# A change to a kernel

A Trainium2 kernel in Tile. Each change is traced through the code before it is run; then its result is given, and at the end why.

## The inputs

From the reference program:

~~~python
D_MODEL = 1024
BATCH = 1
SEQ = 256
DEPTH = 2
PL_DIM = 256
EPS = 1e-6
A_WIDTH = 512
A_GROUPS = 8
CONV_W = 3
SB_HEADS = 8
SB_HEAD_DIM = 64
SB_WIDTH = SB_HEADS * SB_HEAD_DIM
Q_BLOCK = 128
IN_EVEN = 3 * A_WIDTH + 3 * SB_WIDTH
MIX_EVEN = A_WIDTH + SB_WIDTH
C_WIDTH = 2048
C_GROUPS = 8
C_GROUP_DIM = C_WIDTH // C_GROUPS
CHUNK = 128
N_GROUPS = 4
EXP_PER_GROUP = 8
N_EXPERTS = N_GROUPS * EXP_PER_GROUP
TOP_K = 2
D_EXPERT = 256
N_EVEN = (DEPTH + 1) // 2
N_ODD = DEPTH // 2
kernel_name = "hybrid_conv_stickbreak_gmlp_hmoe"
_drawn_inputs = setup_inputs
def setup_inputs(seed: int = 0) -> dict:
    key = jax.random.key(seed)
    ks = jax.random.split(key, 24)
    D = D_MODEL
    return {
        "x": _nrm(ks[0], (BATCH, SEQ, D), 1.0),
        "p": _nrm(ks[1], (DEPTH, BATCH, SEQ, PL_DIM), 1.0),
        "norm_mix": _gain(ks[2], (DEPTH, D)),
        "norm_ffn": _gain(ks[3], (DEPTH, D)),
        "norm_pl": _gain(ks[4], (DEPTH, D)),
        "final_norm": _gain(ks[5], (D,)),
        "w_in_even": _nrm(ks[6], (N_EVEN, D, IN_EVEN), D ** -0.5),
        "conv_w_even": _nrm(ks[7], (N_EVEN, CONV_W, A_WIDTH), CONV_W ** -0.5),
        "w_out_even": _nrm(ks[8], (N_EVEN, MIX_EVEN, D), MIX_EVEN ** -0.5),
        "w_in_odd": _nrm(ks[9], (N_ODD, D, 2 * C_WIDTH), D ** -0.5),
        "g_v_odd": _gain(ks[10], (N_ODD, C_WIDTH)),
        "w_s_odd": _nrm(ks[11], (N_ODD, C_GROUPS, CHUNK, CHUNK), CHUNK ** -0.5),
        "b_s_odd": 1.0 + _nrm(ks[12], (N_ODD, C_GROUPS, CHUNK), 0.02),
        "w_out_odd": _nrm(ks[13], (N_ODD, C_WIDTH, D), C_WIDTH ** -0.5),
        "router_c": _nrm(ks[14], (DEPTH, D, N_GROUPS), D ** -0.5),
        "router_c_b": _nrm(ks[15], (DEPTH, N_GROUPS), 0.01),
        "router_f": _nrm(ks[16], (DEPTH, D, N_EXPERTS), D ** -0.5),
        "router_f_b": _nrm(ks[17], (DEPTH, N_EXPERTS), 0.01),
        "moe_w1": _nrm(ks[18], (DEPTH, N_EXPERTS, D, D_EXPERT), D ** -0.5),
        "moe_w3": _nrm(ks[19], (DEPTH, N_EXPERTS, D, D_EXPERT), D ** -0.5),
        "moe_w2": _nrm(ks[20], (DEPTH, N_EXPERTS, D_EXPERT, D), D_EXPERT ** -0.5),
        "w_pe": _nrm(ks[21], (DEPTH, PL_DIM, D), PL_DIM ** -0.5),
        "w_pg": _nrm(ks[22], (DEPTH, D, D), D ** -0.5),
    }
def setup_inputs(seed=0):
    import zlib
    import numpy as np
    out = dict(_drawn_inputs(seed))
    spreads = {}
    factors = {'norm_pl': 34.405,
     'final_norm': 7.271,
     'g_v_odd': 25.588,
     'b_s_odd': 17.959,
     'router_c_b': 24.66,
     'router_f_b': 3.669}
    for name, (base, spread) in spreads.items():
        noise = np.random.default_rng([zlib.crc32(name.encode()), seed]).standard_normal(out[name].shape)
        drawn = base * np.exp(spread * noise) if base else spread * noise
        out[name] = __import__('jax').numpy.asarray(drawn.astype(out[name].dtype))
    for name, factor in factors.items():
        out[name] = (out[name] * factor).astype(out[name].dtype)
    return out
~~~

## The kernel

This version passes the check below. Parts that the changes do not touch are left out, as marked.

~~~python
from contextlib import ExitStack
import concourse.bass as bass
import concourse.tile as tile
from concourse import mybir
from concourse.bass import ds
F32 = mybir.dt.float32
F32R = mybir.dt.float32r
BF16 = mybir.dt.bfloat16
I32 = mybir.dt.int32
AF = mybir.ActivationFunctionType
ALU = mybir.AluOpType
AX = mybir.AxisListType
P = 128
T = 256
D = 1024
KD = 8
EPS = 1e-6
NG = 4
EPG = 8
NQ = 8
CAP = 32
NE = 32
DE = 256
# ... lines 24 to 32 stand in the diff
AHEAD = 2
OVER_AT = 5
REST_AT = 3
WARM = 28
GAP_WARM = 40
PE_AT = 4
ALIGN = 64
FFN_C, PL_C, MIX_C, NCOL = 28, 44, 60, 68
EVEN_ENG = "aadaad"
def body(tc, x, p, norm_mix, norm_ffn, norm_pl, final_norm,
# ... lines 43 to 49 left out
    cp = ctx.enter_context(tc.tile_pool(name="cp", bufs=1))
    rawp = ctx.enter_context(tc.tile_pool(name="rawp", bufs=BUFS))
    ap_ = ctx.enter_context(tc.tile_pool(name="actp", bufs=2))
    sp_ = ctx.enter_context(tc.tile_pool(name="smallp", bufs=2))
    pp = ctx.enter_context(tc.tile_pool(name="pp", bufs=2, space=bass.MemoryType.PSUM))
    def f(a):
        return a.bitcast(F32)
    def psum(name, tag="mm", dt=F32):
        n = 1024 if tag == "y" else 512
        return pp.tile([P, n], dt, name=name, tag=tag)
    def big(name, shape, dt=F32):
        return rawp.tile(shape, dt, name=name, tag="raw")
    act_tag = {"rbc": "ST", "rows": "ST", "grows": "ST", "jp": "S"}
    def carve(name, *widths):
        t, o, views = big(name, [P, 2048]), 0, []
        for w in widths:
            views.append(t[:, o:o + w])
            o += w
        return views
    def act(name, shape, dt=F32):
        return ap_.tile(shape, dt, name=name, tag=act_tag.get(name, name),
                        bufs=1 if name == "junk" else 2)
    pairs = ("gts", "ss", "rstd", "msq")
    def small(name, shape, dt=F32):
        return sp_.tile(shape, dt, name=name, tag=name, bufs=2 if name in pairs else 1)
    loads, units = [], []
    pos = {"load": 0, "split": 0, "take": 0, "hold": HOLD[0]}
    raws = {}
    done = {}
    def add_unit(srcs, eng="a", pieces=None, col=None):
        loads.append(srcs)
        width = sum(src.shape[1] * src.shape[2] for src, _ in srcs)
        units.append((width, eng, pieces or max(MIX_PIECES, len(srcs)), col))
    def emit_loads():
        while (pos["load"] < len(loads)
               and len(raws) + 2 * len(done) + 1 + SPARE + pos["hold"] <= BUFS):
            i = pos["load"]
            raw = rawp.tile([P, 2048], F32, name="raw", tag="raw")
            for src, o in loads[i]:
                a, b = src.shape[1], src.shape[2]
                nc.sync.dma_start(raw[:, o:o + a * b].rearrange("p (a b) -> p a b", b=b), src)
            raws[i] = raw
            pos["load"] += 1
    def split_pieces(i, apart=False):
        width, eng, pieces, col = units[i]
        wh = rawp.tile([P, 2048], F32R, name="wh", tag="raw")
        wl = rawp.tile([P, 2048], F32R, name="wl", tag="raw")
        raw = raws.pop(i)
        done[i] = (wh, wl)
        def hi(j):
            c = slice(j * width // pieces, (j + 1) * width // pieces)
            if col is not None:
                nc.scalar.activation(wh[:, c], raw[:, c], AF.Copy, scale=cols[:, col + j:col + j + 1])
            elif eng == "a":
                nc.scalar.copy(wh[:, c], raw[:, c])
            else:
                nc.vector.tensor_copy(wh[:, c], raw[:, c])
        def lo(j):
            c = slice(j * width // pieces, (j + 1) * width // pieces)
            if col is not None:
                nc.vector.scalar_tensor_tensor(wl[:, c], raw[:, c], cols[:, col + j:col + j + 1],
                                               f(wh[:, c]), op0=ALU.mult, op1=ALU.subtract)
            else:
                nc.vector.tensor_tensor(wl[:, c], raw[:, c], f(wh[:, c]), op=ALU.subtract)
# ... lines 114 to 119 left out
    def ahead(n=None, between=None):
        while pos["split"] < min(pos["take"] + (AHEAD if n is None else n), len(units)):
            if units[pos["split"]][1] is None:
                pos["split"] += 1
                continue
            for i, pc in enumerate(split_pieces(pos["split"])):
# ... lines 126 to 129 left out
            pos["split"] += 1
            emit_loads()
        if between is not None:
            between()
    def take(b, defer=False, keep=False):
        i = pos["take"]
        ahead(1 if defer else AHEAD + 1)
        pos["take"] += 1
        if not keep:
            for j in [j for j in done if j < i]:
                done.pop(j)
            emit_loads()
        return [w[:, 0:units[i][0]].rearrange("p (a b) -> p a b", b=b) for w in done[i]]
    def take_raw(n, b):
        first = pos["take"]
        pos["take"] += n
        pos["split"] = max(pos["split"], pos["take"])
# ... lines 147 to 149 left out
    def drop_raw(first, n):
        for i in range(first, first + n):
            raws.pop(i)
        emit_loads()
    def col_chunk(w, c0, parts=1, **kw):
        v = w[:, c0:c0 + 256].rearrange("(k p) n -> p k n", p=P)
        n = KD // parts
# ... lines 157 to 167 left out
    def moe_units(li):
# ... lines 169 to 171 left out
        for q in range(NQ):
            four(moe_w1, q, KD)
# ... lines 174 to 177 left out
            four(moe_w3, q, KD)
# ... lines 179 to 212 left out
    h = cp.tile([P, 2, D], F32, name="h")
    grows = act("grows", [8, P])
    rows = act("rows", [NCOL, P])
    nc.sync.dma_start(h[:, 0], x[0, 0:P, :])
    nc.sync.dma_start(grows, norm_mix[0].rearrange("(j c) -> j c", c=P))
    nc.sync.dma_start(h[:, 1], x[0, P:T, :])
    emit_loads()
    ones_b = cp.tile([P, P], BF16, name="ones_b")
    nc.vector.memset(ones_b, 1.0)
    mhalf = cp.tile([P, 2], F32, name="mhalf")
    nc.vector.memset(mhalf, -0.5)
    pone = small("pone", [P, 1])
    nc.vector.memset(pone, 1.0)
    nc.gpsimd.tensor_tensor(pone, pone, mhalf[:, 0:1], op=ALU.pow)
    jp = act("jp", [P, P])
    nc.gpsimd.iota(jp, pattern=[[1, P]], base=0, channel_multiplier=-1,
                   allow_small_or_imprecise_dtypes=True)
    ident = cp.tile([P, P], F32, name="ident")
    nc.vector.tensor_scalar(ident, jp, 0.0, None, op0=ALU.is_equal)
    ident_b = cp.tile([P, P], BF16, name="ident_b")
    nc.vector.tensor_copy(ident_b, ident)
    negmask = cp.tile([P, P], BF16, name="negmask")
    nc.vector.tensor_scalar(negmask, jp, 0.0, NEG, op0=ALU.is_le, op1=ALU.mult)
    negtri = cp.tile([P, P], F32R, name="negtri")
    nc.vector.tensor_scalar(negtri, jp, 0.0, -1.0, op0=ALU.is_le, op1=ALU.mult)
    negones = cp.tile([P, P], F32R, name="negones")
    nc.vector.tensor_scalar(negones, jp, 0.0, -1.0, op0=ALU.mult, op1=ALU.add)
    upper_b = cp.tile([P, P], BF16, name="upper_b")
    nc.vector.tensor_scalar(upper_b, jp, 0.0, None, op0=ALU.is_gt)
    causal = cp.tile([P, P], F32, name="causal")
    nc.vector.tensor_scalar(causal, jp, 0.0, None, op0=ALU.is_ge)
    slots = cp.tile([P, CAP], F32, name="slots")
    nc.gpsimd.iota(slots, pattern=[[1, CAP]], base=-1000, channel_multiplier=0,
                   allow_small_or_imprecise_dtypes=True)
    own = cp.tile([P, 2, EPG], F32, name="own")
    nc.gpsimd.iota(own, pattern=[[-4 * CAP, 2], [CAP, EPG]], base=0, channel_multiplier=-1,
                   allow_small_or_imprecise_dtypes=True)
    low = small("low", [P, 2, EPG])
    nc.vector.tensor_scalar(low, own, float(-CAP), None, op0=ALU.is_gt)
    nc.vector.scalar_tensor_tensor(own, own, 0.0, low, op0=ALU.is_le, op1=ALU.mult)
    thr = cp.tile([P, 8, 8], F32, name="thr")
# ... lines 254 to 256 left out
    for c0, g in ((FFN_C, norm_ffn), (PL_C, norm_pl), (MIX_C, norm_mix[1:2, :])):
        n = 8 * g.shape[0]
        nc.gpsimd.dma_start(rows[c0:c0 + n, :], g.rearrange("l (j c) -> (l j) c", c=P))
    gffn = cp.tile([P, 2, KD], F32, name="gffn")
    nc.gpsimd.dma_start(gffn, norm_ffn.rearrange("l (p k) -> p l k", k=KD))
    cp.tile([P, ALIGN // 4], F32, name="pad")
    nc.gpsimd.dma_start(rows[0:12, :], conv_w_even[0].rearrange("i (j c) -> (i j) c", c=P))
    nc.gpsimd.dma_start(rows[12:28, :], g_v_odd[0].rearrange("(j c) -> j c", c=P))
    gcols = cp.tile([P, 8], F32, name="gcols")
    cols = cp.tile([P, NCOL], F32, name="cols")
    conv_c, gv_c = 0, 12
    def make_cols(dst, src, n, warm=0):
        tpc = psum("tpc", "tp")
        for _ in range(warm):
            nc.tensor.matmul(tpc[:, 128:256], ones_b, ones_b, start=True, stop=True)
        nc.tensor.transpose(tpc[:, 0:n], src, ident[0:n, 0:n])
        nc.vector.tensor_copy(dst, tpc[:, 0:n])
    def router_operands(li):
        wr = cp.tile([P, KD, 36], F32, name=f"wr{li}", tag="wr")
        nc.gpsimd.dma_start(wr[:, :, 0:NG], router_c[li].rearrange("(k p) n -> p k n", p=P))
        nc.gpsimd.dma_start(wr[:, :, NG:36], router_f[li].rearrange("(k p) n -> p k n", p=P))
        br = cp.tile([P, 36], F32, name=f"br{li}", tag="br", bufs=2)
# ... lines 279 to 281 left out
    class Norm:
        def __init__(self):
            self.ss = small("ss", [P, 2, 2])
            self.r = None
        def square(self, tt, n):
            c = slice(n * 512, (n + 1) * 512)
            junk = act("junk", [P, 512], BF16)
            nc.scalar.activation(junk, h[:, tt, c], AF.Square, scale=1.0 / 32.0,
                                 accum_out=self.ss[:, tt, n:n + 1])
        def rstd(self, tts=(0, 1)):
            if self.r is None:
                self.r = small("rstd", [P, 2])
            s = slice(tts[0], tts[-1] + 1)
            rstd_of(self.r[:, s], self.ss[:, s, 0], self.ss[:, s, 1])
            return self.r
        def rows(self):
            ps = psum("rb", "tp")
            for tt in range(2):
                nc.tensor.transpose(ps[:, tt * P:(tt + 1) * P],
                                    self.r[:, tt:tt + 1].to_broadcast([P, P]), ident)
            rb = act("rbc", [P, T])
            nc.vector.tensor_copy(rb, ps[:, 0:T])
            return rb
    def rstd_of(r, a, b):
        e = small("msq", [P, 2])[:, 0:a.shape[1]]
        nc.vector.scalar_tensor_tensor(e, a, EPS, b, op0=ALU.add, op1=ALU.add)
        nc.gpsimd.tensor_tensor(r, e, mhalf[:, 0:a.shape[1]], op=ALU.pow)
    def turned(tt, n):
        tp = psum("tp", "tp")
        for j in range(4):
            k = 4 * n + j
            nc.tensor.transpose(tp[:, j * P:(j + 1) * P], h[:, tt, k * P:(k + 1) * P], ident)
        return tp.rearrange("p (k t) -> p k t", t=P)
    def turn(tt, n, hi, lo, col=None):
        tv = turned(tt, n)
        dh = hi[:, 4 * n:4 * n + 4, tt * P:(tt + 1) * P]
        if col is not None:
            xt = big("xt", [P, 4, P])
            g = cols[:, col + 4 * n:col + 4 * n + 4].unsqueeze(2).to_broadcast([P, 4, P])
# ... lines 321 to 327 left out
    def proj_cols(xH, xL, first=False):
# ... lines 329 to 331 left out
        for c in range(2):
            s = slice(c * P, (c + 1) * P)
            o = ps[:, c * T:(c + 1) * T]
            seqs.append([[(o, w[:, k, s], xx[:, k, :]) for k in range(KD)]
                         for w, xx in ((wh, xH), (wh, xL), (wl, xH))])
        if first:
            seq = [m for i in range(3) for k in range(KD) for m in (seqs[0][i][k], seqs[1][i][k])]
        else:
            seq = [m for c in range(2) for i in range(3) for m in seqs[c][i]]
        for i, (o, w, xx) in enumerate(seq):
            st = i == 0 or (not first and i == 3 * KD)
            nc.tensor.matmul(o, w, xx, start=st, stop=True if first else i % (3 * KD) == 3 * KD - 1,
                             skip_group_check=first)
        return ps.rearrange("p (c t) -> p c t", t=T)
    def proj_rows(xH, xL, tag="mm", hook=None, mid=None):
        pss = [psum("pr", tag)[:, 0:512] for _ in range(2)]
# ... lines 348 to 356 left out
    def rows_part(ps, xH, xL, wh, wl, i, tt, c, between=None):
# ... lines 358 to 360 left out
    def out_acc(ps, ys, first, last, after=None, more=0):
        ahead(1 if last else AHEAD + 1 + more)
        wh, wl = take(D, True)
        for n in range(2):
            c = slice(n * 512, (n + 1) * 512)
            for tt in range(2):
                s = slice(tt * P, (tt + 1) * P)
                mm3(ps[tt][:, c], [(yH[:, s], yL[:, s]) for yH, yL in ys],
# ... lines 369 to 371 left out
    def add_h(ps, tt, n):
        c = slice(n * 512, (n + 1) * 512)
        nc.vector.tensor_tensor(h[:, tt, c], h[:, tt, c], ps, op=ALU.add)
# ... lines 375 to 377 left out
    def permuted(xc, tt):
        nc.scalar.copy(xc[:, tt], h[:, tt, :].rearrange("t (p k) -> t k p", k=KD))
    def finish_mixer(li, ops, ys, nxt, wr):
        pos["hold"] = MOE_HOLD[0]
        g = cols[:, FFN_C + 8 * li:FFN_C + 8 * li + 8].unsqueeze(2).to_broadcast([P, KD, 36])
        nc.vector.tensor_tensor(wr, wr, g, op=ALU.mult)
        hT = big("hT", [P, KD, T])
        lps = psum("lps", "mm")
        def logits(tt, n):
            for k in range(4 * n, 4 * n + 4):
                nc.tensor.matmul(lps[:, tt * 64:tt * 64 + 36], hT[:, k, tt * P:(tt + 1) * P],
                                 wr[:, k, :], start=(tt == 0 and k == 0), stop=True,
                                 skip_group_check=True)
        def after(tt, n):
            add_h(ops[tt][:, n * 512:(n + 1) * 512], tt, n)
            if n == 0 or tt == 0:
                nxt.square(tt, n)
            if (tt, n) == (0, 1):
                turn_plain(0, 0, hT)
# ... lines 397 to 402 stand in the diff
        nxt.rstd()
        logits(0, 0)
        turn_plain(1, 1, hT)
        xc = big("xc", [P, 2, KD, P])
        for tt in range(2):
            permuted(xc, tt)
# ... lines 409 to 412 left out
        for _ in range(GAP_WARM):
            nc.tensor.matmul(wps[:, 0:P], ones_b, ones_b, start=True, stop=True)
        return lps, xc
    def bt(a):
        return a.unsqueeze(1).to_broadcast([P, 2, T])
    def even_mixer(norm, late_loads):
        xH = big("xTH", [P, KD, T], F32R)
        xL = big("xTL", [P, KD, T], F32R)
        nc.scalar.activation(small("warm", [P, 1]), mhalf[:, 0:1], AF.Square)
        make_cols(gcols, grows, 8, WARM)
        xps = [psum("xps", t)[:, 0:512].rearrange("p (k a t) -> p k a t", a=2, t=P)
               for t in ("y", "y", "tp", "tp")]
        for tt in range(2):
            for k in range(KD):
                nc.tensor.transpose(xps[k // 2][:, k % 2, tt, :], h[:, tt, k * P:(k + 1) * P],
                                    ident)
        first = split_pieces(0, apart=True)
        pos["split"] = 1
        def view(a):
            return a.rearrange("p (a t) -> p a t", t=P)
        for n in range(2):
            norm.square(0, n)
        for k in range(KD):
# ... lines 436 to 453 stand in the diff
        make_cols(cols, rows, NCOL)
        rb = norm.rows()
        nc.vector.scalar_tensor_tensor(qk[:, 0, 0:2, :], ps, 0.125, bt(rb), op0=ALU.mult,
                                       op1=ALU.mult)
        ps = proj_cols(xH, xL)
        nc.vector.scalar_tensor_tensor(qk[:, 0, 2:4, :], ps, 0.125, bt(rb), op0=ALU.mult,
                                       op1=ALU.mult)
        rb2 = act("rbc", [P, T])
        nc.vector.tensor_tensor(rb2, rb, rb, op=ALU.mult)
        for i in range(2):
            ps = proj_cols(xH, xL)
# ... lines 465 to 471 stand in the diff
        yL = big("yL", [P, 8, T], F32R)
        zs, sps, xs = {}, {}, {}
        def att_z(hp):
            z = pp.tile([P, 2, 512], F32, name="z", tag="y")
            rows = [slice(i * 64, (i + 1) * 64) for i in range(2)]
            for i, rr in enumerate(rows):
                nc.tensor.matmul(z[:, i, 0:256], qk[rr, 1, hp, 0:P], qk[rr, 0, hp, :], start=True,
                                 stop=True)
            for i, rr in enumerate(rows):
                nc.tensor.matmul(z[:, i, 256:384], qk[rr, 1, hp, P:T], qk[rr, 0, hp, P:T],
                                 start=False, stop=True, skip_group_check=True)
            for i in range(2):
                for c in (0, 256):
                    nc.tensor.matmul(z[:, i, c:c + P], ident_b, negmask, start=False, stop=True,
                                     skip_group_check=True)
            zs[hp] = z
        def att_soft(hps):
            att = big("att", [P, 2, 2, 384])
            for i, hp in enumerate(hps):
                sps[hp] = att[:, i]
                nc.scalar.activation(sps[hp], zs[hp][:, :, 0:384], AF.Abs)
            ahead(3)
            for hp in hps:
                nc.scalar.activation(sps[hp], sps[hp], AF.Exp, scale=-1.0)
            for hp in hps:
                nc.scalar.activation(sps[hp], sps[hp], AF.Ln, bias=1.0)
            for hp in hps:
                nc.vector.scalar_tensor_tensor(sps[hp], zs[hp][:, :, 0:384], 0.0, sps[hp],
                                               op0=ALU.max, op1=ALU.add)
                x = rawp.tile([P, 2048], F32R, name="spx", tag="raw")
                xs[hp] = [x[:, j * 768:j * 768 + 768].rearrange("p (i t) -> p i t", i=2)
                          for j in range(2)]
                nc.scalar.copy(xs[hp][0], sps[hp])
                nc.vector.tensor_tensor(xs[hp][1], sps[hp], f(xs[hp][0]), op=ALU.subtract)
        def att_sum(hp):
            z = zs[hp]
            for i in range(2):
                for x in xs[hp]:
                    nc.tensor.matmul(z[:, i, 0:384], negtri, x[:, i], start=False, stop=True,
                                     skip_group_check=True)
                for x in xs[hp]:
                    nc.tensor.matmul(z[:, i, 128:256], negones, x[:, i, 256:384], start=False,
                                     stop=True, skip_group_check=True)
            nc.scalar.activation(sps[hp], z[:, :, 0:384], AF.Exp)
        def att_av(hp):
            aT = sps[hp]
            yb = psum("yb", "tp")[:, 0:T]
            for tt, c in ((0, slice(0, T)), (1, slice(P, T))):
                for i in range(2):
                    vs = slice(hp * P + i * 64, hp * P + (i + 1) * 64)
                    nc.tensor.matmul(yb[i * 64:(i + 1) * 64, c], v[:, tt, vs],
                                     aT[:, i, c.start + 128 * tt:c.stop + 128 * tt],
# ... lines 524 to 543 stand in the diff
            nc.vector.tensor_tensor(acc, bps, acc, op=ALU.mult)
            nc.scalar.copy(yH[:, 2 * i:2 * i + 2, :], acc)
            nc.vector.tensor_tensor(yL[:, 2 * i:2 * i + 2, :], acc, f(yH[:, 2 * i:2 * i + 2, :]),
                                    op=ALU.subtract)
        for i in range(2):
# ... lines 549 to 562 stand in the diff
            conv_out(bps, acc, i)
        pos["hold"] = HOLD[1]
        ops = [psum("ops", "y") for _ in range(2)]
        nxt = Norm()
        for i, kt in enumerate(EVEN_ORDER):
            ys = [(yH[:, kt + j, :], yL[:, kt + j, :]) for j in range(2)]
            if i < 3:
                out_acc(ops, ys, i == 0, False, more=i == 2)
            if i == 3:
                lps, xc = finish_mixer(0, ops, ys, nxt, late["r"][0])
# ... lines 573 to 578 stand in the diff
            pss = proj_rows(xH, xL, ("mm", "y")[b % 2], hook=hook if b == 0 else None)
            if b == 0:
                r = norm.rstd()
            if b == 1:
                rb = norm.rows()
            if b == 2:
                make_w_sT()
            for tt in range(2):
                nc.scalar.activation(v[tt][:, b, :], pss[tt], AF.Gelu_apprx_tanh,
                                     scale=r[:, tt:tt + 1])
                sq = act("junk", [P, 512], BF16)
# ... lines 590 to 598 stand in the diff
        ss = small("ssv", [P, 2, 2])
        nc.vector.tensor_tensor(ss, ssp[:, :, 0:2], ssp[:, :, 2:4], op=ALU.add)
        rv = small("rv", [P, 2])
        rstd_of(rv, ss[:, :, 0], ss[:, :, 1])
        wms = big("wms", [P, 2, 8, P])
        for c in range(2):
            nc.vector.tensor_scalar(wms[:, c], w_sT, rv[:, c:c + 1], None, op0=ALU.mult)
        def gate(i, u):
            u, gt = u
            gps = psum("gps", "tp").rearrange("p (j t) -> p j t", t=T)
            for j in range(2):
                dt = 2 * i + j
                for c in range(2):
                    vs = slice((dt % 4) * P, (dt % 4) * P + P)
                    nc.tensor.matmul(gps[:, j, c * P:(c + 1) * P], v[c][:, dt // 4, vs],
                                     wms[:, c, i, :], start=True, stop=True)
            for j in range(2):
                dt = 2 * i + j
                bb = b_bc[:, i, :].unsqueeze(1).to_broadcast([P, 2, P])
                nc.vector.scalar_tensor_tensor(
                    gt[:, j, :].rearrange("p (c t) -> p c t", t=P),
# ... lines 620 to 633 stand in the diff
        for i in range(8):
            ys_next = gate(i + 1, u) if i < 7 else None
            if i < 7:
                out_acc(ops, ys, i == 0, False, more=i == 6)
# ... lines 638 to 646 stand in the diff
    def turn_p(ptok):
        pHL = big("pHL", [P, 2, 2, T], F32R)
        pH, pL = pHL[:, 0], pHL[:, 1]
        for tt in range(2):
            tp = psum("tp", "tp")
            for k in range(2):
                nc.tensor.transpose(tp[:, k * P:(k + 1) * P], ptok[:, tt, k::2], ident)
# ... lines 654 to 663 left out
        mm3(ps, [(pH[:, j, s], pL[:, j, s]) for j in range(2)],
            [(wh[:, j, n * 512:(n + 1) * 512], wl[:, j, n * 512:(n + 1) * 512])
             for j in range(2)], True, True)
        nc.scalar.copy(pe[:, tt, n * 512:(n + 1) * 512], ps)
    def moe(li, norm, lps, xc, br):
        r = norm.r
        lg = small("lg", [P, 2, 36])
        def bc(a, n):
            return a.unsqueeze(2).to_broadcast([P, 2, n])
        def rank_in(vals, n, tagp):
            d = small(tagp + "d", [P, 2, n, n])
            nc.vector.tensor_tensor(d, vals.unsqueeze(2).to_broadcast([P, 2, n, n]),
                                    vals.unsqueeze(3).to_broadcast([P, 2, n, n]), op=ALU.subtract)
            nc.vector.tensor_tensor(d, d, thr[:, 0:n, 0:n].unsqueeze(1).to_broadcast([P, 2, n, n]),
                                    op=ALU.is_gt)
            rk = small(tagp + "r", [P, 2, n])
            nc.vector.tensor_reduce(rk, d, axis=AX.X, op=ALU.add)
            return rk
# ... lines 682 to 687 stand in the diff
                                           br, op0=ALU.mult, op1=ALU.add)
        lc = lg[:, :, 0:NG]
        G = small("G", [P, 2, NG])
        nc.vector.tensor_scalar(G, rank_in(lc, NG, "c"), 0.5, None, op0=ALU.is_lt)
        pr = small("pr", [P, 2, NG, EPG])
        nc.vector.tensor_tensor(pr, lg[:, :, NG:36].rearrange("p a (g e) -> p a g e", e=EPG),
                                G.unsqueeze(3).to_broadcast([P, 2, NG, EPG]), op=ALU.mult)
        lsel = small("lsel", [P, 2, EPG])
        nc.vector.tensor_reduce(lsel, pr.rearrange("p a g e -> p a e g"), axis=AX.X, op=ALU.add)
        rk = rank_in(lsel, EPG, "f")
        Mb = small("Mb", [P, 2, NG, EPG], BF16)
        for tt in range(2):
# ... lines 700 to 703 left out
        for tt in range(2):
            o = rps[:, NE * tt:NE * tt + NE]
            for a in range(tt + 1):
                nc.tensor.matmul(o, ones_b if a < tt else upper_b, Mf[:, a, :],
                                 start=(tt == 0), stop=True, skip_group_check=True)
        for a in range(2):
            nc.tensor.matmul(rps[:, 64:64 + NE], ones_b, Mf[:, a, :], start=False,
                             stop=True, skip_group_check=True)
        rank = rps[:, 0:64].rearrange("p (a e) -> p a e", a=2)
        place = small("place", [P, 2, NE])
        nc.vector.scalar_tensor_tensor(place, Mf, -1000.0, rank, op0=ALU.mult, op1=ALU.add)
        S, xg = {}, {}
        def select(g):
            S[g] = act("S", [P, 2, EPG, CAP])
            for tt in range(2):
                nc.vector.tensor_tensor(
                    S[g][:, tt], place[:, tt, g * EPG:(g + 1) * EPG].unsqueeze(2).to_broadcast(
                        [P, EPG, CAP]),
                    slots.unsqueeze(1).to_broadcast([P, EPG, CAP]), op=ALU.is_equal)
            S[g] = S[g].rearrange("p a e s -> p a (e s)")
        def gather(g, k0, n, tag, c0=0, c1=256):
            if k0 == 0 and c0 == 0:
                xg[g] = big("xg", [P, KD, 256])
            m = c1 - c0
            ps = psum("gat", tag)[:, 0:n * m].rearrange("p (k t) -> p k t", t=m)
            for k in range(n):
                for tt in range(2):
                    nc.tensor.matmul(ps[:, k], xc[:, tt, k0 + k, :], S[g][:, tt, c0:c1],
                                     start=(tt == 0), stop=(tt == 1))
            nc.vector.tensor_tensor(xg[g][:, k0:k0 + n, c0:c1], ps,
                                    gffn[:, li, k0:k0 + n].unsqueeze(2).to_broadcast([P, n, m]),
                                    op=ALU.mult)
        select(0)
        gather(0, 0, 4, "y", 0, P)
        gather(0, 4, 4, "y", 0, P)
        mc, m1 = small("mc", [P, 2]), small("m1", [P, 2])
        nc.vector.tensor_reduce(mc, lc, axis=AX.X, op=ALU.max)
        nc.vector.tensor_reduce(m1, lsel, axis=AX.X, op=ALU.max)
        ec = small("ec", [P, 2, NG])
# ... lines 743 to 746 left out
        nc.scalar.activation(small("warm", [P, 1]), mhalf[:, 0:1], AF.Silu)
        nc.vector.scalar_tensor_tensor(lsel, rk, 1.5, lsel, op0=ALU.is_lt, op1=ALU.mult)
        zf = small("zf", [P, 2])
        nc.vector.tensor_reduce(zf, lsel, axis=AX.X, op=ALU.add)
        zc = small("zcs", [P, 2])
        nc.vector.tensor_reduce(zc, ec, axis=AX.X, op=ALU.add)
        nc.vector.tensor_tensor(zf, zf, zc, op=ALU.mult)
        rz = small("rz", [P, 2])
# ... lines 755 to 757 left out
        comb = cp.tile([P, 2, NG, EPG + 1], F32, name="comb", tag="comb")
        nc.vector.tensor_tensor(comb[:, :, :, 0:EPG], *by_expert(lsel, G), op=ALU.mult)
        nc.vector.tensor_copy(comb[:, :, :, EPG], bc(r, NG))
        over = cp.tile([P, 2, NE], F32, name="over", tag="over")
        for tt in range(2):
            nc.vector.scalar_tensor_tensor(
                over[:, tt].rearrange("p (g e) -> p g e", e=EPG),
                rank[:, tt].rearrange("p (g e) -> p g e", e=EPG), float(CAP),
                comb[:, tt, :, 0:EPG], op0=ALU.is_ge, op1=ALU.mult)
        cmi = small("cmi", [P, NE + 1], I32)
        nc.vector.tensor_copy(cmi[:, 0:NE], rps[:, 64:64 + NE])
        cmax = small("cmax", [P, 1])
        nc.vector.tensor_reduce(cmax, rps[:, 64:64 + NE], axis=AX.X, op=ALU.max)
        nc.vector.tensor_copy(cmi[:, NE:NE + 1], cmax)
        def up(w, q, ws, by):
# ... lines 773 to 775 left out
            for e0 in range(0, 4, by):
                for k in range(KD):
                    for e in range(e0, e0 + by):
                        c = (q % 2) * P + e * CAP
                        nc.tensor.matmul(ps[e * CAP:(e + 1) * CAP, :], x[:, k, c:c + CAP],
                                         ts[e][:, k, :], start=(k == 0), stop=(k == KD - 1))
                drop_raw(first + e0, by)
            return ps
        def places(q):
            c = slice((q % 2) * P, (q % 2 + 1) * P)
            s = S[q // 2]
# ... lines 787 to 790 left out
            for tt in range(2):
                nc.tensor.transpose(ps[:, 128 + tt * P:128 + (tt + 1) * P], s[:, tt, c], ident)
            gt = small("gts", [P, 2])
            nc.vector.tensor_copy(gt[:, 1:2], ps[:, EPG:EPG + 1])
            nc.vector.scalar_tensor_tensor(small("gjunk", [P, EPG]), ps[:, 0:EPG], 1.0,
                                           own[:, q % 2, :], op0=ALU.mult, op1=ALU.mult,
                                           accum_out=gt[:, 0:1])
            st = act("ST", [P, T], F32R)
            nc.scalar.copy(st, ps[:, 128:128 + T])
            return gt, st
        def silu(ps, gt):
            sl = act("sl", [P, DE])
            nc.scalar.activation(sl, ps, AF.Silu, scale=gt[:, 1:2])
            return sl
        def hidden(sl, ps):
            he = act("he", [P, DE])
            nc.vector.tensor_tensor(he, sl, ps, op=ALU.mult)
            return he
        def turn_hidden(he, gs=None):
            tp = psum("htp", "tp")
            for j in range(2):
                nc.tensor.transpose(tp[:, j * P:(j + 1) * P], he[:, j::2], ident)
# ... lines 813 to 816 left out
        def down(gs, after=None):
# ... lines 818 to 832 left out
        def weigh(ps, gt, n, o):
            c = slice(n * 512, (n + 1) * 512)
            nc.scalar.activation(o[:, 0, c], ps[:, c], AF.Copy, scale=gt[:, 0:1])
            nc.vector.scalar_tensor_tensor(o[:, 1, c], ps[:, c], gt[:, 0:1], f(o[:, 0, c]), op0=ALU.mult,
# ... lines 837 to 844 left out
        def overflow():
            cnt = nc.values_load(cmi[0:1, NE:NE + 1], min_val=0, max_val=T)
            with tc.If(cnt > CAP):
                xT = big("xov", [P, KD, T])
                tmp = big("tov", [P, 8, DE])
                for k in range(KD):
                    ps = psum("xop", "tp")[:, 0:T]
                    for tt in range(2):
                        nc.tensor.transpose(ps[:, tt * P:(tt + 1) * P], xc[:, tt, k, :], ident)
                    nc.scalar.activation(xT[:, k, :], ps, AF.Copy,
                                         scale=gffn[:, li, k:k + 1])
                with tc.For_i(0, NE, 1) as ei:
                    def whole(w, k):
                        t = rawp.tile([P, 2048], F32, name="wo", tag="raw")
# ... lines 859 to 862 left out
                    w1, w3, w2 = whole(moe_w1, KD), whole(moe_w3, KD), whole(moe_w2, 2)
                    for tt in range(2):
                        hp = psum("hps", "mm")
                        for i, wt in enumerate((w1, w3)):
                            for k in range(KD):
                                nc.tensor.matmul(hp[:, i * DE:(i + 1) * DE],
                                                 xT[:, k, tt * P:(tt + 1) * P], wt[:, k, :],
                                                 start=(k == 0), stop=(k == KD - 1))
                        sl, he = tmp[:, 4 * tt], tmp[:, 4 * tt + 1]
                        nc.scalar.activation(sl, hp[:, 0:DE], AF.Silu, scale=r[:, tt:tt + 1])
                        nc.vector.scalar_tensor_tensor(he, sl, over[:, tt, ds(ei, 1)],
                                                       hp[:, DE:2 * DE], op0=ALU.mult,
                                                       op1=ALU.mult)
                        gT = turn_hidden(he, tmp[:, 4 * tt + 2].rearrange("p (j t) -> p j t", j=2))
# ... lines 877 to 887 left out
        def down_out(q, gs, pl):
            ps = down(gs)
            o = big("o", [P, 2, D], F32R)
# ... lines 891 to 894 left out
        pos["hold"] = MOE_HOLD[4]
        pl, gs = {}, None
        for q in range(NQ):
            p1 = up(1, q, take_raw(4, DE), 4)
            if q == PE_AT - 1:
                pos["hold"] = MOE_HOLD[1]
# ... lines 901 to 903 left out
            if q > 0:
                gs = turn_hidden(he)
                down_out(q - 1, gs, pl.pop(q - 1))
            if q == PE_AT:
                pe = big("pe", [P, 2, D])
# ... lines 909 to 914 left out
            he = hidden(sl, p3)
# ... lines 916 to 920 left out
            if q % 2 == 1 and q // 2 < NG - 1:
                select(q // 2 + 1)
                for k0 in range(0, KD, 2):
                    gather(q // 2 + 1, k0, 2, "tp")
            if q == OVER_AT:
                pos["hold"] = MOE_HOLD[2]
            if q == OVER_AT + 1:
                overflow()
                pos["hold"] = MOE_HOLD[3]
                emit_loads()
        pos["hold"] = HOLD[2]
        gs = turn_hidden(he)
        oF = big("oF", [P, D])
        gt, st = pl.pop(NQ - 1)
# ... lines 935 to 937 left out
        def after(ps, n):
            c = slice(n * 512, (n + 1) * 512)
            nc.scalar.activation(oF[:, c], ps[:, c], AF.Copy, scale=gt[:, 0:1])
            if n == 0:
                first.extend(split_pieces(pos["split"], apart=True))
                pos["split"] += 1
# ... lines 944 to 953 left out
        xH = big("xTH", [P, KD, T], F32R)
        xL = big("xTL", [P, KD, T], F32R)
        pss = [sums(0, 0), sums(1, 0)]
        add_h(pss[0], 0, 0)
        nxt.square(0, 0)
# ... lines 959 to 962 left out
        nxt.square(1, 0)
# ... lines 964 to 967 left out
        def rest():
            pss.append(sums(1, 1))
            for tt in range(2):
                add_h(pss[2 + tt], tt, 1)
                nxt.square(tt, 1)
            nxt.rstd()
        return pe, nxt, xH, xL, rest
    def per_layer(norm, pe, xH, xL, rest, turn_next=None):
        nxt = Norm()
        if turn_next is None:
            hg = big("hg", [P, 2, D])
            g = big("grow", [P, D])
# ... lines 980 to 987 left out
        def sigmoid(ps, tt, gt):
            nc.scalar.activation(gt, ps, AF.Sigmoid, scale=r[:, tt:tt + 1])
            return gt
        def gated(gt, tt, c):
            nc.vector.tensor_tensor(gt, gt, pe[:, tt, c], op=ALU.mult)
            nc.vector.tensor_tensor(h[:, tt, c], h[:, tt, c], gt, op=ALU.add)
        def quarters(pss, n, piece=None):
            gts = carve("gts", 512, 512)
# ... lines 996 to 999 left out
            for tt in range(2):
# ... lines 1001 to 1004 left out
                nxt.square(tt, n)
# ... lines 1006 to 1008 left out
        r = norm.r
        nc.scalar.activation(small("warm", [P, 1]), mhalf[:, 0:1], AF.Sigmoid)
        if turn_next is not None:
            quarters(pss, 0)
            pss = proj_rows(xH, xL, "y", hook=hook1)
            (piece,) = split_pieces(pos["split"], apart=True)
            pos["split"] += 1
# ... lines 1016 to 1020 left out
        sq = small("ss3", [P, 3])
        rr = small("rfin", [P, 2])
        cs = [(0, 0, 512), (1, 0, 256), (1, 256, 512)]
        pss = []
        for j, (tt, c0, c1) in enumerate(cs):
# ... lines 1026 to 1028 left out
        gts = carve("gts", 512, 256, 256)
# ... lines 1030 to 1041 left out
        for j, (tt, c0, c1) in enumerate(cs):
# ... lines 1043 to 1047 left out
            junk = act("junk", [P, 512], BF16)
            nc.scalar.activation(junk[:, 0:c1 - c0], h[:, tt, o], AF.Square, scale=1.0 / 32.0,
                                 accum_out=sq[:, j:j + 1])
            nc.vector.tensor_tensor(hg[:, tt, o], h[:, tt, o], g[:, o], op=ALU.mult)
            if j == 1:
                sigmoid(pss[2], 1, gts[2])
                rstd_of(rr[:, 0:1], nxt.ss[:, 0, 0:1], sq[:, 0:1])
                nc.vector.tensor_tensor(sq[:, 1:2], sq[:, 1:2], nxt.ss[:, 1, 0:1], op=ALU.add)
# ... lines 1056 to 1060 left out
    def load_p(li):
        t = big("ptok", [P, 2, 256])
# ... lines 1063 to 1067 left out
    norm, lps, xc = even_mixer(Norm(), late_loads)
    pe, norm, pxH, pxL, rest = moe(0, norm, lps, xc, late["r"][1])
    xT = {}
    def turn_next(tt, n):
        if not xT:
            xT["h"] = big("xTH1", [P, KD, T], F32R)
            xT["l"] = big("xTL1", [P, KD, T], F32R)
        turn(tt, n, xT["h"], xT["l"], MIX_C)()
    norm = per_layer(norm, pe, pxH, pxL, rest, turn_next)
    wsb = big("wsb", [P, 2, 8, P])
    w_sT, b_bc = wsb[:, 0], wsb[:, 1]
    w_raw = big("w_raw", [P, 8, P])
    nc.gpsimd.dma_start(w_raw, w_s_odd[0].rearrange("g t s -> t g s"))
    nc.gpsimd.dma_start(b_bc.rearrange("p g t -> p (g t)"),
                        b_s_odd.rearrange("o g t -> o (g t)").to_broadcast([P, 1024]))
    wr, br = router_operands(1)
    def make_w_sT():
        for g0 in (0, 4):
            tp = psum("wtp", "tp")
            for k in range(4):
                nc.tensor.transpose(tp[:, k * P:(k + 1) * P], w_raw[:, g0 + k, :], ident)
            nc.vector.tensor_tensor(w_sT[:, g0:g0 + 4, :], tp.rearrange("p (k t) -> p k t", t=P),
                                    causal.unsqueeze(1).to_broadcast([P, 4, P]), op=ALU.mult)
    def hook():
        for t in range(2):
            turn_next(t, 1)
    norm, lps, xc = odd_mixer(norm, xT["h"], xT["l"], w_sT, b_bc, make_w_sT, wr, hook)
    pe, norm, pxH, pxL, rest = moe(1, norm, lps, xc, br)
    per_layer(norm, pe, pxH, pxL, rest)
# ... lines 1097 to 1100 left out
def kernel(**inputs):
# ... lines 1102 to 1107 left out
    for name in _INS:
        a = np.ascontiguousarray(inputs[name])
        arrays[f"in_{name}_dram"] = a
        args.append(nc.dram_tensor(f"in_{name}_dram", a.shape, mybir.dt.from_np(a.dtype),
                                   kind="ExternalInput").ap())
    args.append(nc.dram_tensor("out_0_dram", (1, T, D), F32, kind="ExternalOutput").ap())
# ... lines 1114 to 1117 left out
~~~

## The check

Each version is built for the chip and then run in the instruction-level simulator with its race detector on. The run must end, and the outputs must be finite and agree with the reference within bounds. A version can fail by a data race, a semaphore race, a deadlock, NaN or inf, wrong values, a read of memory that it has not written, or a refusal by the build. The simulator fills memory that was never written with NaN and refuses most reads of bytes that still belong to an earlier tile. Tile gives a tile its slot at its first write; tiles of one tag take their slots in the order in which the code first writes them, while other ready work may be reordered; a deadlock over slots is found when the kernel is built. The race detector takes semaphore waits and drains, with what follows from them, as order. Queue order serves between TensorE's matmuls and transposes, except in the row-tile case below; on another engine it does not order a compute instruction's write after an earlier compute instruction's read, whatever the distance. It also counts as data races, when nothing orders them, two engines on one PSUM bank and 32-partition quadrant, reads included; two matmuls from different row tiles of one tiling mode into one bank and quadrant; and two Pool instructions in which different Q7 cores both read or both write the same 16 partitions, the cores being counted from each operand's start partition. A wait on an engine's compute instruction covers its earlier compute instructions. Most reads of SBUF or PSUM bytes last written under another tensor's name are refused, padding included.

## Change 1, to the kernel above

~~~diff
--- before.py
+++ after.py
@@ -24,9 +24,9 @@
 HEADS = 8
 NEG = -1.0e30
 BUFS = 24
-SPARE = 4
-HOLD = (10, 2, 9, 9, 6)
-MOE_HOLD = (-2, 3, 8, 4, -1)
+SPARE = 1
+HOLD = (9, 2, 10, 8, 8, 6, 8)
+MOE_HOLD = (1, 6, 11, 7, 2, 1)
 UP_PIECES = 2
 DOWN_PIECES = 2
 MIX_PIECES = 1
@@ -397,6 +397,7 @@
                 turn_plain(1, 0, hT)
         out_acc(ops, ys, False, True, after)
         done.clear()
+        pos["hold"] = MOE_HOLD[5]
         emit_loads()
         turn_plain(0, 1, hT)
         nxt.square(1, 1)
@@ -436,18 +437,19 @@
             nc.scalar.activation(view(xH[:, k, :]), xps[k // 2][:, k % 2], AF.Copy,
                                  scale=gcols[:, k:k + 1])
         first[0][0]()
+        for n in range(2):
+            norm.square(1, n)
         for k in range(KD):
             if k == 3:
                 first[1][0]()
             nc.vector.scalar_tensor_tensor(view(xL[:, k, :]), xps[k // 2][:, k % 2],
                                            gcols[:, k:k + 1], view(f(xH[:, k, :])),
                                            op0=ALU.mult, op1=ALU.subtract)
+            if k == KD - 2:
+                r = norm.rstd()
         first[0][1]()
         first[1][1]()
         emit_loads()
-        for n in range(2):
-            norm.square(1, n)
-        r = norm.rstd()
         late_loads()
         qk = big("qk", [P, 2, 4, T])
         ps = proj_cols(xH, xL, first=True)
@@ -465,7 +467,8 @@
             nc.vector.tensor_tensor(qk[:, 1, 2 * i:2 * i + 2, :], ps, bt(rb), op=ALU.mult)
         vps = proj_rows(xH, xL)
         ahead()
-        v = big("v", [P, 2, 512])
+        vc = big("vc", [P, 4, 512])
+        v, zc, hs = vc[:, 0:2], *[vc[:, j].rearrange("p (c t) -> p c t", c=2) for j in (2, 3)]
         for tt in range(2):
             nc.scalar.activation(v[:, tt], vps[tt], AF.Copy, scale=r[:, tt:tt + 1])
         yH = big("yH", [P, 8, T], F32R)
@@ -524,20 +527,18 @@
                                      start=(tt == 0), stop=True, skip_group_check=tt == 1)
             nc.scalar.copy(yH[:, 4 + hp, :], yb)
             nc.vector.tensor_tensor(yL[:, 4 + hp, :], yb, f(yH[:, 4 + hp, :]), op=ALU.subtract)
-        def halves(a):
-            return a.rearrange("p (c t) -> p c t", c=2)
-        def conv(gps, hs, zc, acc, i):
-            nc.vector.memset(zc[:, :, 0:2], 0.0)
-            nc.vector.tensor_tensor(zc[:, :, 2:T + 2], gps, hs, op=ALU.mult)
+        def conv(gps, i):
+            nc.vector.tensor_tensor(zc, gps, hs, op=ALU.mult)
+            acc = hs
             for c in range(2):
-                j = 2 * i + c
-                nc.vector.tensor_scalar(acc[:, c], zc[:, c, 0:T], cols[:, conv_c + j:conv_c + j + 1], None,
+                j = conv_c + 2 * i + c
+                nc.vector.tensor_scalar(acc[:, c], zc[:, c], cols[:, j + 8:j + 9], None,
                                         op0=ALU.mult)
-                for w in (1, 2):
-                    nc.vector.scalar_tensor_tensor(acc[:, c], zc[:, c, w:T + w],
-                                                   cols[:, conv_c + 4 * w + j:conv_c + 4 * w + j + 1],
-                                                   acc[:, c],
-                                                   op0=ALU.mult, op1=ALU.add)
+                for w in (1, 0):
+                    o = 2 - w
+                    nc.vector.scalar_tensor_tensor(acc[:, c, o:T], zc[:, c, 0:T - o],
+                                                   cols[:, j + 4 * w:j + 4 * w + 1],
+                                                   acc[:, c, o:T], op0=ALU.mult, op1=ALU.add)
             nc.vector.tensor_tensor(acc, acc, bt(rb), op=ALU.mult)
             return acc
         def conv_out(bps, acc, i):
@@ -549,14 +550,15 @@
             pair = (2 * i, 2 * i + 1)
             for hp in pair:
                 att_z(hp)
+            if i == 1:
+                pos["hold"] = HOLD[4]
             att_soft(pair)
             hps = proj_cols(xH, xL)
-            hs, zc, acc = [halves(a) for a in carve("conv", 2 * T, 2 * T + 4, 2 * T)]
             nc.vector.tensor_tensor(hs, hps, bt(rb2), op=ALU.mult)
             gps = proj_cols(xH, xL)
             for hp in pair:
                 att_sum(hp)
-            acc = conv(gps, hs, zc, acc, i)
+            acc = conv(gps, i)
             bps = proj_cols(xH, xL)
             for hp in pair:
                 att_av(hp)
@@ -573,6 +575,7 @@
         return nxt, lps, xc
     def odd_mixer(norm, xH, xL, w_sT, b_bc, make_w_sT, wr, hook):
         rb = None
+        pos["hold"] = HOLD[6]
         v = [big("v0", [P, 4, 512]), big("v1", [P, 4, 512])]
         ssp = small("ssp", [P, 2, 4])
         for b in range(4):
@@ -590,9 +593,11 @@
                 nc.vector.scalar_tensor_tensor(sq, v[tt][:, b, :], 1.0 / 2048, v[tt][:, b, :],
                                                op0=ALU.mult, op1=ALU.mult,
                                                accum_out=ssp[:, tt, b:b + 1])
-        def proj_u():
+        ug = big("ug", [P, 2, 2, 2, T])
+        yb = big("yb", [P, 2, 2, 2, T], F32R)
+        def proj_u(n):
             ups = proj_cols(xH, xL)
-            u, gt = [a.rearrange("p (c t) -> p c t", c=2) for a in carve("u", 2 * T, 2 * T)]
+            u, gt = ug[:, n % 2, 0], ug[:, n % 2, 1]
             nc.vector.tensor_tensor(u, ups, bt(rb), op=ALU.mult)
             nc.scalar.activation(u, u, AF.Gelu_apprx_tanh)
             return u, gt
@@ -620,14 +625,13 @@
                     gps[:, j, :].rearrange("p (c t) -> p c t", t=P),
                     cols[:, gv_c + dt:gv_c + 1 + dt], bb, op0=ALU.mult, op1=ALU.add)
             nc.vector.tensor_tensor(gt, gt, u, op=ALU.mult)
-            yHL = big("yHL", [P, 2, 2, T], F32R)
-            yH, yL = yHL[:, 0], yHL[:, 1]
+            yH, yL = yb[:, i % 2, 0], yb[:, i % 2, 1]
             nc.scalar.copy(yH, gt)
             nc.vector.tensor_tensor(yL, gt, f(yH), op=ALU.subtract)
             return [(yH[:, j, :], yL[:, j, :]) for j in range(2)]
-        u = proj_u()
+        u = proj_u(0)
         ys = gate(0, u)
-        u = proj_u()
+        u = proj_u(1)
         ops = [psum("ops", "y") for _ in range(2)]
         pos["hold"] = HOLD[3]
         nxt = Norm()
@@ -638,9 +642,9 @@
             else:
                 lps, xc = finish_mixer(1, ops, ys, nxt, wr)
             if i < 6:
-                u = proj_u()
+                u = proj_u(i + 2)
             if i == 5:
-                pos["hold"] = HOLD[4]
+                pos["hold"] = HOLD[5]
                 emit_loads()
             ys = ys_next
         return nxt, lps, xc
@@ -682,6 +686,8 @@
         def by_expert(a, b):
             return (a.unsqueeze(2).to_broadcast([P, 2, NG, EPG]),
                     b.unsqueeze(3).to_broadcast([P, 2, NG, EPG]))
+        pos["hold"] = 0
+        emit_loads()
         rps = psum("rps", "mm")
         for tt in range(2):
             nc.vector.scalar_tensor_tensor(lg[:, tt], lps[:, tt * 64:tt * 64 + 36], r[:, tt:tt + 1],
~~~

### Trace

1. Hunks in order.
 - Constants: `SPARE` 4→1, `HOLD` and `MOE_HOLD` get new values and lengths. They only bound `emit_loads`, hence tag "raw" (24 slots).
 - `finish_mixer`: sets `pos["hold"] = MOE_HOLD[5]` before its `emit_loads()`.
 - `even_mixer` start: `norm.square(1, n)` and `norm.rstd()` move earlier (`ss`, `rstd`, `junk`).
 - `v` becomes `vc` [P,4,512], one raw slot holding `v`, `zc`, `hs`.
 - `conv`: no zero padding; the taps accumulate over shifted ranges in `hs`; the `carve("conv", ...)` slot is gone; `HOLD[4]` is set at i = 1.
 - `odd_mixer`: `HOLD[6]` at entry; persistent `ug` and `yb`, one raw slot each, indexed by parity; `HOLD[5]` at i = 5.
 - `moe`: `pos["hold"] = 0` and `emit_loads()` before `rps`.

2. Norm move. `rstd()` reads `ss[:, s, 0]` and `ss[:, s, 1]` for both tt. `square(0, n)` comes before the xH loop and `square(1, n)` after it, both ahead of `k == KD - 2`, so all four columns are written by then. `r` is used later, at the scaling of `v`, and `norm.rows()` reads `self.r` later still. Order is sound.

3. Conv arithmetic. Old: acc[t] = w0·z[t−2] + w1·z[t−1] + w2·z[t], with two zero columns. New: `cols[:, j + 8:j + 9]` is w2, for `j = conv_c + 2 * i + c`. Then w = 1 gives o = 1 and adds z[0:255] to acc[1:256]; w = 0 gives o = 2 and adds z[0:254] to acc[2:256]. These are the same sums. Does `acc = hs` destroy an input? `zc` is formed first, by `nc.vector.tensor_tensor(zc, gps, hs, op=ALU.mult)`, and `hs` is not needed as a factor again. Views `vc[:, 2]` and `vc[:, 3]` are [P,512] split to [P,2,256], matching `gps`. Every byte read is written in this tile first, and Tile orders the repeated write of `hs` at i = 1.

4. `ug` and `yb`. Both are 2·2·2·256 = 2048 words, one slot. `proj_u(0)` writes half 0, and `gate(0, u)` uses it. `proj_u(1)` writes half 1. Trip i = 0: `gate(1)` reads half 1, `out_acc` uses `yb` half 0, `proj_u(2)` rewrites `ug` half 0 after `gate(0)` in program order. Trip i = 5: `proj_u(7)` goes to half 1, after `gate(6)` has taken half 0. Trip i = 6: `gate(7)` rewrites `yb` half 1, whose reader, `out_acc` of trip 5, came earlier. Trip 7 only finishes. Tile adds the waits for these reuses, so values and races close.

5. Slot rule. `len(raws) + 2 * len(done) + 1 + SPARE + pos["hold"] <= BUFS` is tested before a load, so after it raws + 2·done is at most 24 − `SPARE` − hold.

6. Even mixer, hold 9: cap 14. Other raw tiles at the busiest place: `xTH`, `xTL`, `qk`, `vc`, `yH`, `yL`, `att`, two `spx` = 9. Total 23. A split adds `wh` and `wl` while its raw tile still lives, but the entry taken last is dead by then, so the steady count stays at r + 6 = 14. The start is higher: 14 raws, then unit 0 split gives 13 + 1 + 2 = 16 plus `xTH`, `xTL` = 18; splitting units 1 and 2 reaches 18 + 2 = 20. It fits.

7. At i = 1 `HOLD[4]` = 8 makes the cap 15, and 15 + 9 = 24. This fits exactly; one slot from `conv` is gone, which pays for it.

8. Output stage and `finish_mixer(0)`. `MOE_HOLD[0]` = 1 gives a cap of 24 − 1 − 1 = 22. The old values gave 24 − 4 + 2 = 22, the same. At the last unit: 20 raws, `wh`, `wl`, `yH`, `yL` = 24, and `hT` follows in `after`. Does `hT` block? The matmuls for tt = 1, n = 1 do not read `hT`, so as ready work they can run and free four slots. After `done.clear()` with `MOE_HOLD[5]` = 1 the raws reach 22, and `hT` and `xc` bring 24.

9. Entry of `moe`. `pos["hold"] = 0`, and `done` is empty. The test with 22 raws is 22 + 0 + 1 + 1 + 0 = 24 ≤ 24, so one more load is emitted: 23 raws. By then `hT` has served its logits (part of that tail is left out) and its slot can be given to this load. Live: 23 raws + `xc` = 24.

10. Next new tile of the tag: `gather(0, 0, 4, "y", 0, P)` runs `xg[g] = big("xg", [P, KD, 256])`, also tag "raw", first written by the multiply with `gffn`. That is tile 25. Which of the 24 can be freed without it? `xc` is read by this same gather and by the later groups' gathers. The raws are MoE weights in order: `four(moe_w1, ...)`, `four(moe_w3, ...)` and what follows. The first to go are those in `up(1, q, take_raw(4, DE), 4)`, released after matmuls whose stationary operand is `x[:, k, c:c + CAP]`; the assignment of `x` is left out, but the gathered `xg` is what is built for it. Any other consumer of a loaded unit is emitted after `xg`, and a split would need two further raw slots behind it in tag order.

11. Could the 23rd load stay behind `xg`? It is emitted first, and tiles of one tag are first written in code order, so it takes its slot first. Are there enough loads to reach 23? Eight w1 and w3 units per q over eight q give 64 before anything else. Does the old version survive the same count? Its cap was 22 with no load at this place: 22 + `xc` + `xg` = 24, exactly full. The added line brings the sum to 25.

12. Later places. Before the q loop `pos["hold"] = MOE_HOLD[4]` = 2 lowers the cap to 21, but only after the gather, so it cannot recall an emitted load. The second `moe` call has the same entry.

13. Weighing. Arithmetic, new views and reuse orders close. The slot count at `gather(0, ...)` does not: `xg` waits for a slot, the slots wait for matmuls on `xg`. No reordering of other work breaks the ring, and it is found when the kernel is built, before any simulated race or value. The forecast is a deadlock over the "raw" slots.

Verdict before the run: it deadlocks (chance of passing: 6 in 100).

### Result

The version deadlocked.

~~~text
DeadlockException: Deadlock detected!
Tile xg_1305 (needed by I-1315, InstTensorTensor from kernel.py::739) is waiting for a slot of tag 'raw' of pool 'rawp' (bufs=24); all of that tag's slots are held by raw_1037, raw_1039, raw_1041, raw_1043, raw_1045, raw_1047, raw_1049, raw_1079, raw_1105, raw_1107, raw_1136, raw_1138, raw_1140, raw_1188, raw_1190, raw_1271, raw_511, raw_637, raw_718, raw_823, raw_825, raw_881, raw_962, xc_1214.
If the tiles on a line above must be live at the same time, raise bufs= for their tag or give some of them another tag.
  line 1120, in kernel: with tile.TileContext(nc) as tc:
~~~

## Trying a fix

Steps 9 to 11 found it: the message's 23 `raw` tiles plus `xc_1214` fill `bufs=24`, and `xg_1305` is the 25th. `pos["hold"] = 0` admits the 23rd load. The repair must cap raws at 22 there, so the bound itself is changed.

~~~diff
--- before.py
+++ after.py
@@ -687,5 +687,5 @@
             return (a.unsqueeze(2).to_broadcast([P, 2, NG, EPG]),
                     b.unsqueeze(3).to_broadcast([P, 2, NG, EPG]))
-        pos["hold"] = 0
+        pos["hold"] = 1
         emit_loads()
         rps = psum("rps", "mm")
~~~

With hold 1, 22 raws give 22 + 1 + 1 + 1 = 25 and no load is emitted, so 22 + `xc` + `xg` = 24 fits in both `moe` calls. The q loop's caps of 21, 17, 12 and 16 equal the old ones. The risk is a hidden deadlock where caps rose: `HOLD[2]` (11 to 13), `HOLD[6]` at 15 beside `w_raw` and `wsb`, or the 21 of `HOLD[1]`. Printed counts reach 24 but not beyond; left-out lines leave doubt. Chance of passing: 76 in 100.

The patched version passed the check.

The run confirms that hold 1 closes the fault and that the raised caps hide no second deadlock; the patched version was not run on a chip. The patch cures the fault. It gives up a part of the change: the 23rd load before the gather. With 22 raws live, the added `emit_loads()` in `moe` now admits nothing, because `finish_mixer` already left the hold at 1. No other printed place needs mending.

## Why change 1 failed

The deciding rule is that a tile takes its slot at its first write, in code order within a tag. This is the stated behaviour of Tile, and the message fits it: a load emitted earlier cannot stand behind `xg`, and the raws are given back only by work that needs `xg`.

Before the change, `SPARE` 4 with `MOE_HOLD[0]` = -2 kept the cap at 22, and no load was emitted between `finish_mixer` and the gather.

On a chip. The build stops while the instructions are being ordered, so no program exists and nothing reaches a chip.

The trace in hindsight. Steps 9 to 11 decided it, and their count of slots holds: 23 raws, `xc` and `xg`.

One clause of step 2 is false: `norm.rows()` does not read `self.r` later than the scaling of `v`, since `rb = norm.rows()` stands before `vps = proj_rows(xH, xL)`; both still come after `norm.rstd()`, so nothing hangs on it. Step 10 rested on the left-out assignment of `x`, and said so. Step 11's "64 before anything else" rested on left-out lines inside `moe_units`, and is likely false, since the loop over q calls `down_out(q - 1, ...)` and units are taken in the order in which they are added; the outcome needs only enough loads for 23 to be live, which the message confirms.

Steps 6 to 8 counted slots past left-out lines such as `late_loads`. The patched version keeps those caps, and it was built without a deadlock. It also keeps the moved norm, the new convolution and the `ug` and `yb` tiles of steps 2 to 4, and it passed, so the check found neither a race nor a wrong value in them.

To carry over. When a change lets more prefetched loads in ahead of the first write of another tile of the same tag, whether by a lower hold or by an added call, add all the loads live there, the other live tiles and that new tile against `bufs`, and check whether any holder can be freed without the new tile.
